# A change to a kernel

A Trainium2 kernel in Tile. Each change is traced through the code before it is run; then its result is given, and at the end why.

## The inputs

From the reference program:

~~~python
D_MODEL = 2048
BATCH = 1
SEQ = 256
DEPTH = 2
CTX_LEN = 256
GRID_W = 64
N_MOD = 6
NORM_EPS = 1e-6
NEG_INF = -1e30
ATTN_HEAD_DIM = 128
ATTN_Q_HEADS = (D_MODEL // 2) // ATTN_HEAD_DIM
ATTN_KV_HEADS = max(1, ATTN_Q_HEADS // 4)
ATTN_GROUP = ATTN_Q_HEADS // ATTN_KV_HEADS
WINDOW = 128
ATTN_BLOCK = 128
ROPE_THETA = 10000.0
GDN_HEAD_DIM = 128
GDN_HEADS = (D_MODEL // 2) // GDN_HEAD_DIM
GDN_CONV = 5
DELTA_CHUNK = 64
N_DIR = 2
FOURIER_GROUPS = 8
FOURIER_GROUP_DIM = D_MODEL // FOURIER_GROUPS
FFN_HIDDEN = -(-(8 * D_MODEL) // (3 * 256)) * 256
ATTN_W = ATTN_Q_HEADS * ATTN_HEAD_DIM
KV_W = ATTN_KV_HEADS * ATTN_HEAD_DIM
GDN_W = GDN_HEADS * GDN_HEAD_DIM
IN_SPLITS = (ATTN_W, KV_W, KV_W, 3 * GDN_W, GDN_W, N_DIR * GDN_HEADS, N_DIR * GDN_HEADS)
IN_WIDTH = sum(IN_SPLITS)
IN_OFFSETS = tuple(int(o) for o in np.cumsum(IN_SPLITS)[:-1])
MIX_WIDTH = ATTN_W + GDN_W
kernel_name = 'hybrid_swa_gdn_fourier_dit_trunk'
~~~

The reference program's inputs, by name, type and shape:

~~~text
x: float32 [1, 256, 2048]
c: float32 [1, 2048]
ctx: float32 [1, 256, 2048]
c_ctx: float32 [2048]
w_ada: float32 [2, 2048, 12288]
b_ada: float32 [2, 12288]
g_pre_mix: float32 [2, 2048]
g_post_mix: float32 [2, 2048]
g_pre_ffn: float32 [2, 2048]
g_post_ffn: float32 [2, 2048]
w_in: float32 [1, 2048, 5664]
w_conv: float32 [1, 5, 3072]
attn_sink: float32 [1, 8]
gdn_a_log: float32 [1, 2, 8]
gdn_dt_bias: float32 [1, 2, 8]
gdn_norm: float32 [1, 128]
w_out_mix: float32 [1, 2048, 2048]
w_fourier: float32 [1, 2048, 2048]
w_gate: float32 [2, 2048, 5632]
w_up: float32 [2, 2048, 5632]
w_down: float32 [2, 5632, 2048]
~~~

## The kernel

This version passes the check below. Parts that the changes do not touch are left out, as marked.

~~~python
import math
from contextlib import ExitStack
import numpy as np
import concourse.bass as bass
import concourse.tile as tile
from concourse import mybir
from concourse._compat import with_exitstack
F32 = mybir.dt.float32
F32R = mybir.dt.float32r
BF16 = mybir.dt.bfloat16
AF = mybir.ActivationFunctionType
ALU = mybir.AluOpType
AX = mybir.AxisListType
P = 128
D = 2048
KC = D // P
SEQ = 256
HID = 5632
NJ = HID // 512
JA = 6
EPS = 1e-6
HD = 128
NEG = -1.0e30
SQ = HD ** -0.5
AHEAD = 1
YS = 1.0
YF = 18
ORATE = 5.0
F0RATE = 3.9
FRATE = 0
F1RATE = 10.0
LD1 = 3
LD2 = 4
LD3 = 3.5
LD4 = 4.5
YSUB = 1.5
MAN = []
MAN2 = []
GATE = 0
PSPLIT = 0
NACT = 2
MSHARE = 1.0
MRATE = 4
WHO = "ddppdd" + "dgdgpd" * 4 + "dg"
PRE = 4
SK_EV = 2
SK_M = 2
SK_P = 3
def ada_split():
    return [(m, k) for k in range(KC) for m in range(2)], WHO
@with_exitstack
def trunk(ctx: ExitStack, tc: tile.TileContext, a: dict, dbg=None, stop=None):
    nc = tc.nc
    if dbg is None:
        dbg = lambda name, ap: None
    sb = ctx.enter_context(tc.tile_pool(name="sb", bufs=1))
    ps = ctx.enter_context(tc.tile_pool(name="ps", bufs=1, space=bass.MemoryType.PSUM))
    dr = ctx.enter_context(tc.tile_pool(name="dr", bufs=2, space=bass.MemoryType.DRAM))
    uid = [0]
    def T(shape, tag, bufs, dt=F32):
        uid[0] += 1
        return sb.tile(list(shape), dt, tag=tag, bufs=bufs, name=f"{tag}_{uid[0]}")
    def C(shape, name, dt=F32):
        return sb.tile(list(shape), dt, tag=name, bufs=1, name=name)
    def big(shape, dt=F32):
        return T(shape, "S16", 4, dt)
    def t4(shape, dt=F32):
        return T(shape, "T4", 2, dt)
    def kch(shape, dt=F32):
        return T(shape, "KCH", 2, dt)
    def ktok(shape, dt=F32):
        return T(shape, "KTOK", 1, dt)
    def vtok(shape, dt=F32):
        return T(shape, "VTOK", 1, dt)
    def zt(shape, dt=F32):
        return T(shape, "ZT", 4, dt)
    def at(shape, dt=F32):
        return T(shape, "A", 2, dt)
    def qch(shape, dt=F32):
        return T(shape, "QCH", 2, dt)
    def e2(shape, dt=F32):
        return T(shape, "E2", 3, dt)
    def c2(shape, dt=F32):
        return T(shape, "C2", 3, dt)
    def acc():
        uid[0] += 1
        return ps.tile([P, 512], F32, tag="acc", bufs=4, name=f"acc_{uid[0]}")
    def sm():
        uid[0] += 1
        return ps.tile([P, 512], F32, tag="sm", bufs=4, name=f"sm_{uid[0]}")
    clock = [0.0]
    def mm(out, l, r, start, stop):
        clock[0] += max(64, int(np.prod(r.shape[1:]))) * (4 if r.dtype == F32 else 1) / 2400.0
        nc.tensor.matmul(out, l, r, start=start, stop=stop)
    def col(n):
        return T([P, 8], "col", 10)[:, 0:n]
    V = nc.vector
    S = nc.scalar
    def split(hi, lo, src):
        S.activation(hi, src, AF.Copy)
        V.tensor_sub(lo, src, hi.bitcast(F32))
    pace = [0.0, 0.0]
    latest = []
    nload = [0]
    def every(us):
        pace[:] = [us, clock[0] + us]
    pool_share = [0, 0]
    ahead = []
    seq = []
    def load_w(src, n=1024):
        if not seq and not ahead:
            return load_w1(src, n)
        while seq and len(ahead) < 1 + AHEAD:
            ahead.append(load_w1(seq.pop(0)))
        return ahead.pop(0)
    def load_w1(src, n=1024):
        nload[0] += 1
        raw = T([P, 1024], "araw", 2) if not pace[0] and nload[0] % 5 > 2 else T([P, 1024], "raw", 3)
        nc.sync.dma_start(raw[:, :n], src)
        out = []
        for c in range(0, n, 512):
            w = min(512, n - c)
            hi = T([P, 512], "whi", 4, F32R)
            lo = T([P, 512], "wlo", 4, F32R)
            S.activation(hi[:, :w], raw[:, c:c + w], AF.Copy)
            pool_share[1] += pool_share[0]
            eng = V
            if pool_share[1] >= 1.0:
                pool_share[1] -= 1.0
                eng = nc.gpsimd
            eng.tensor_sub(lo[:, :w], raw[:, c:c + w], hi[:, :w].bitcast(F32))
# ... lines 132 to 134 left out
    ident = C([P, P], "ident")
# ... lines 136 to 162 left out
    gains = C([P, 4, 2, KC], "gains")
# ... lines 164 to 168 left out
    dy = dr.tile([2, 2, 8, 4, 32, 32], F32, tag="dy", name="dy", bufs=1)
# ... lines 170 to 176 left out
    nc.gpsimd.dma_start(gnorm, a["gnorm"])
    def bcast_cols(dst, cols):
        n = len(cols)
        for q in range(0, n, 4):
            p = sm()
            m = min(4, n - q)
            for i in range(m):
                mm(p[:, i * P:(i + 1) * P], cols[q + i].to_broadcast([P, P]), ident, True, True)
            S.activation(dst(q, m), p[:, 0:m * P], AF.Copy)
# ... lines 186 to 190 left out
    bcast_cols(lambda q, m: ccb[q // 8][:, (q % 8) * P:(q % 8 + m) * P],
               [c2c[:, k, 1:2] for k in range(KC)])
    def ada_dot(w, rows, dst, junk):
        V.scalar_tensor_tensor(out=junk, in0=w, scalar=1.0, in1=rows, op0=ALU.mult,
                               op1=ALU.mult, accum_out=dst)
# ... lines 196 to 215 left out
    def bg(n):
        for _ in range(n):
            if ada_n[0] < 320:
                next(ada_it)
                ada_n[0] += 1
    def ada_until(mods):
        bg(max(0, 32 * mods - ada_n[0]))
    def rstd(ssq, n, dim):
        r = col(n)
        v = col(n)
        V.tensor_scalar(v, ssq, 1.0 / dim, EPS, ALU.mult, ALU.add)
        S.activation(r, v, AF.Sqrt)
        V.reciprocal(r, r)
        q = col(n)
        V.tensor_tensor(out=q, in0=r, in1=r, op=ALU.mult)
        V.tensor_tensor(out=q, in0=q, in1=v, op=ALU.mult)
        V.tensor_scalar(q, q, -0.5, 1.5, ALU.mult, ALU.add)
        V.tensor_tensor(out=r, in0=r, in1=q, op=ALU.mult)
        return r
# ... lines 235 to 240 left out
    def sraw():
        tag, n = (("araw", 2), ("OG", 2), ("ZT", 4))[nraw[0] % 3]
        nraw[0] += 1
        return T([P, 1024], tag, n)
# ... lines 245 to 283 left out
        src = (xt, ct)[i // 2][:, i % 2]
        nc.sync.dma_start(src, (a["x"], a["ctx"])[i // 2][i % 2])
        S.activation(kch([P, D], BF16), src, AF.Square, accum_out=ssq[:, i:i + 1])
    r0 = rstd(ssq, 4, D)
    dg = c2([P, 2, 2, P])
# ... lines 289 to 293 left out
        for i, src in enumerate((ct, xt)):
# ... lines 295 to 298 left out
    hT = [[big([P, KC, SEQ], F32R) for _ in range(2)] for _ in range(2)]
    def mod_h(scale, shift, src, hi, lo, eng=V):
        S.activation(hi, src, AF.Identity, scale=scale, bias=shift)
        tmp = T([P, 256], "K1", 3)
        eng.tensor_scalar(tmp, src, scale, shift, ALU.mult, ALU.add)
        eng.tensor_sub(lo, tmp, hi.bitcast(F32))
    def mm3(out, w, wsl, s, k, first, last, off):
        wh, wl = w
        o = out[:, off:off + 256]
        mm(o, wh[:, wsl], hT[s][0][:, k, :], first, False)
        mm(o, wl[:, wsl], hT[s][0][:, k, :], False, False)
        mm(o, wh[:, wsl], hT[s][1][:, k, :], False, last)
    def mm3w(out, w, wsl, k, first, last):
        mm3(out, w, wsl, 1, k, first, False, 0)
        mm3(out, w, wsl, 0, k, False, last, 256)
# ... lines 314 to 316 left out
    def mod_k(k):
        V.tensor_tensor(out=mk[:, k], in0=aacc[:, k, :, :, 0], in1=aacc[:, k, :, :, 1], op=ALU.add)
        V.tensor_tensor(out=mk[:, k], in0=mk[:, k], in1=bada[:, 0, 0:2, k:k + 1].to_broadcast([P, 2, 2]), op=ALU.add)
        V.tensor_scalar(sc1[:, k], mk[:, k, 1], 1.0, gains[:, 0, 0, k:k + 1], ALU.add, ALU.mult)
        for s in range(2):
            mod_h(sc1[:, k, s:s + 1], mk[:, k, 0, s:s + 1], xnT[k // 2][:, k % 2, (1 - s) * 256:(2 - s) * 256],
                  hT[s][0][:, k], hT[s][1][:, k], nc.gpsimd)
    wk = {}
    def proj_k(k):
        w = wk.pop(k)
        for b in range(4):
            mm3w(p0[b], w[0], slice(b * P, (b + 1) * P), k, k == 0, k == KC - 1)
        mm3(p0q, w[1], slice(0, P), 0, k, k == 0, False, 0)
        mm3(p0q, w[1], slice(P, 2 * P), 0, k, False, k == KC - 1, 256)
        mm3w(pab[0:32], w[1], slice(2 * P, 2 * P + 32), k, k == 0, k == KC - 1)
# ... lines 332 to 354 left out
        V.tensor_tensor(out=l, in0=x, in1=l, op=ALU.subtract)
        V.tensor_scalar(l, l, -1e-3, 1e-3, ALU.max, ALU.min)
        V.scalar_tensor_tensor(out=y, in0=l, scalar=1.0, in1=y, op0=ALU.add, op1=ALU.mult)
# ... lines 358 to 365 left out
    V.tensor_tensor(out=zz[:, 0], in0=pv[:, :, 0:16],
                    in1=smallr[:, 0:1, :].to_broadcast([P, 4, 16]), op=ALU.add)
# ... lines 368 to 370 left out
    V.tensor_tensor(out=za, in0=za, in1=zz, op=ALU.min)
    za = exp_fine(za, [P, 2, 4, 16])
    S.activation(za, za, AF.Ln, bias=1.0)
    V.scalar_tensor_tensor(out=zz, in0=zz, scalar=0.0, in1=za, op0=ALU.max, op1=ALU.add)
    ea = exp_fine(smallr[:, 1, :], [P, 16])
    gg = C([P, 4, 8, 2], "gg")
    V.scalar_tensor_tensor(out=gg.rearrange("p c h d -> p c (h d)"), in0=zz[:, 0], scalar=-1.0,
                           in1=ea.unsqueeze(1).to_broadcast([P, 4, 16]), op0=ALU.mult, op1=ALU.mult)
# ... lines 379 to 386 left out
    for d in range(2):
        gd = T([P, 32], "gd", 2)
        V.tensor_copy(gd.rearrange("p (c h) -> p c h", c=4), gg[:, :, :, d])
        mm(pgc[:, d * 32:(d + 1) * 32], tri[:, d, :], gd, True, True)
        mm(pgc[:, 64 + d * 32:96 + d * 32], ones, gd, True, True)
        V.tensor_copy(gc[:, :, :, d], pgc[:, d * 32:(d + 1) * 32].rearrange("p (c h) -> p c h", c=4))
        V.tensor_copy(gl[:, :, :, d], pgc[:, 64 + d * 32:96 + d * 32].rearrange("p (c h) -> p c h", c=4))
    V.scalar_tensor_tensor(out=lbmg.rearrange("p c h d -> p c (h d)"), in0=zz[:, 1], scalar=-1.0,
                           in1=gc.rearrange("p c h d -> p c (h d)"), op0=ALU.mult, op1=ALU.subtract)
    S.activation(egc, gc, AF.Exp)
    S.activation(egl, gl, AF.Exp)
    def conv_silu(p, blk, dst, n):
        ca = c2([P, n, 256])
        pv = p[:, 0:n * 256].rearrange("p (s t) -> p s t", s=n)
        S.activation(ca, pv, AF.Copy, scale=wconv[:, blk, 2:3])
        for j in (0, 1, 3, 4):
            o = j - 2
            lo, hi = max(0, -o), min(256, 256 - o)
            V.scalar_tensor_tensor(out=ca[:, :, lo:hi], in0=pv[:, :, lo + o:hi + o],
                                   scalar=wconv[:, blk, j:j + 1], in1=ca[:, :, lo:hi],
                                   op0=ALU.mult, op1=ALU.add)
        S.activation(dst, ca.rearrange("p s t -> p (s t)"), AF.Silu)
    ogdn = [None, None]
    heads = {}
    lens = C([P, 4, 2, 6], "lens")
    fins_left = {g: 6 for g in range(4)}
    dK = dr.tile([4, P, 2, 512], F32, tag="dK", name="dK", bufs=1)
    dKt = dr.tile([4, P, 2, 512], F32, tag="dKt", name="dKt", bufs=1)
    dVt = dr.tile([4, P, 2, 512], F32, tag="dVt", name="dVt", bufs=1)
    dQ = dr.tile([4, P, 2, 256], F32, tag="dQ", name="dQ", bufs=1)
    def turn(src, dst):
        p = sm()
        for c in range(4):
            nc.tensor.transpose(p[:, c * P:(c + 1) * P], src[:, c * P:(c + 1) * P], ident)
        S.activation(dst, p, AF.Copy)
        return dst
    def fin_k(g, hh, p, H=None):
        kc = e2([P, 512]) if H is None else H["K"][:, hh]
        conv_silu(p, 8 + 2 * g + hh, kc, 2)
        if H is None:
            S.dma_start(dK[g][:, hh], kc)
        yield YF
        kt = turn(kc, e2([P, 512]) if H is None else H["Kt"][:, hh].rearrange("p c f -> p (c f)"))
        if H is None:
            S.dma_start(dKt[g][:, hh], kt)
        sq = c2([P, 4, HD])
        kv_ = kt.rearrange("p (c f) -> p c f", c=4)
        V.tensor_tensor(out=sq, in0=kv_, in1=kv_, op=ALU.mult)
        V.tensor_reduce(out=lens[:, g, hh, 0:4], in_=sq, op=ALU.add, axis=AX.X)
        fins_left[g] -= 1
    def fin_v(g, hh, p, H=None):
        vc = e2([P, 512]) if H is None else H["V"][:, hh]
        conv_silu(p, 16 + 2 * g + hh, vc, 2)
        yield YF
        if H is None:
            S.dma_start(dVt[g][:, hh], turn(vc, e2([P, 512])))
        else:
            turn(vc, H["Vt"][:, hh].rearrange("p c f -> p (c f)"))
        fins_left[g] -= 1
    def fin_q(g, hh, p, H=None):
        qc = c2([P, 256]) if H is None else H["Q"][:, hh]
        conv_silu(p, 2 * g + hh, qc, 1)
        if H is None:
            S.dma_start(dQ[g][:, hh], qc)
        yield YF
        sq = T([P, 256], "K1", 3)
        V.tensor_tensor(out=sq, in0=qc, in1=qc, op=ALU.mult)
        yield 3
        pq = sm()
        for c in range(2):
            mm(pq[:, c:c + 1], sq[:, c * P:(c + 1) * P], ones[:, 0:1], True, True)
        V.tensor_copy(lens[:, g, hh, 4:6], pq[:, 0:2])
        fins_left[g] -= 1
    todo = []
    done = set()
    def add(gen, name=None):
        todo.append([gen, clock[0], name])
    def step():
        while pace[0] and pace[1] <= clock[0]:
            pace[1] += pace[0]
            bg(1)
        for t in list(todo):
            if t[1] <= clock[0]:
                d = next(t[0], None)
                if d is None:
                    todo.remove(t)
                    done.add(t[2])
                else:
                    t[1] = clock[0] + d * YS
    def drain(name=None):
        while todo and (name is None or name not in done):
            clock[0] = max(clock[0], min(t[1] for t in todo))
            step()
    def gdn_proj(g):
        for fin, base, n in ((fin_k, 8, 2), (fin_v, 16, 2), (fin_q, 0, 1)):
            for hh in range(2):
                p = acc()
                for hf in range(2):
                    w = load_w(a["w_gdn"][base + 2 * g + hh, hf])
                    for kk in range(8):
                        k = hf * 8 + kk
                        sl = slice(kk % 4 * P, (kk % 4 + 1) * P)
                        if n == 2:
                            mm3w(p, w[kk // 4], sl, k, k == 0, k == KC - 1)
                        else:
                            mm3(p, w[kk // 4], sl, 0, k, k == 0, k == KC - 1, 0)
                        step()
                add(fin(g, hh, p))
        add(gdn_a(g), f"a{g}")
        add(gdn_b(g), f"b{g}")
    def bl(i, n=32):
        return slice(n * i, n * i + n)
    def gdn_a(g):
        while fins_left[g] or (g > 0 and f"a{g - 1}" not in done) or (g > 1 and f"b{g - 2}" not in done):
            yield 1
        if g == 0:
            K, Q = H["K"], H["Q"]
        else:
            K, Q = kch([P, 2, 512]), qch([P, 2, 256])
            S.dma_start(K, dK[g])
            S.dma_start(Q, dQ[g])
        hs = slice(2 * g, 2 * g + 2)
        gs = T([P, 128], "gsc", 2)
        off = [0]
        def sc_(*shape):
            n = int(np.prod(shape))
            v = gs[:, off[0]:off[0] + n]
            off[0] += n
            if len(shape) == 2:
                return v.rearrange("p (c h) -> p c h", c=shape[0])
            return v.rearrange("p (c h d) -> p c h d", c=shape[0], h=shape[1])
# ... lines 518 to 523 left out
        S.activation(rk, lk, AF.Exp, scale=-0.5)
        S.activation(nk, lk[:, 2:4], AF.Exp, scale=0.5)
        S.activation(rq, lq, AF.Exp, scale=-0.5)
# ... lines 527 to 533 left out
        V.tensor_tensor(out=so2, in0=nk, in1=rq, op=ALU.mult)
# ... lines 535 to 538 left out
        V.tensor_tensor(out=dvs, in0=B, in1=gl[:, :, hs, :], op=ALU.add)
        S.activation(dvs, dvs, AF.Exp)
        prow = sm()
        for c in range(4):
            nc.tensor.transpose(prow[0:4, c * P:(c + 1) * P], R[:, c].rearrange("p h d -> p (h d)"), ident)
        split(rowhl[0:4], rowhl[32:36], prow[0:4, :])
        yield 3
        Z = [zt([P, 4, 2, P]) for _ in range(2)]
        Zv = [Z[d].rearrange("p c h f -> p (c h) f") for d in range(2)]
        A = at([P, 2, 2, 2, P])
        for hh in range(2):
            pg = sm()
            for c in range(4):
                cs = slice(c * P, (c + 1) * P)
                mm(pg[:, cs], K[:, hh, cs], K[:, hh, cs], True, True)
            pk = sm()
            for c in range(2):
                mm(pk[:, c * P:(c + 1) * P], K[:, hh, 256 + c * P:256 + (c + 1) * P],
                   Q[:, hh, c * P:(c + 1) * P], True, True)
            for d in range(2):
                q = hh * 2 + d
                pe = sm()
                mm(pe, selr[:, q, :], rowhl, True, False)
                for c in range(4):
                    mm(pe[:, c * P:(c + 1) * P], identb, maskd[d], False, c == 3)
                E = e2([P, 4, P])
# ... lines 565 to 576 left out
        dz = dr.tile([2, 8, 4, 32, 32], F32, tag="dz", name=f"dz{g}")
        S.dma_start(dz.rearrange("d e b r c -> (b r) (d e) c"), Zc.rearrange("p d e c -> p (d e) c"))
        YZ = t4([P, 4, 16, 16])
# ... lines 580 to 587 left out
        V.tensor_tensor(out=Zc.rearrange("p d e c -> p (d e) c"), in0=Zc.rearrange("p d e c -> p (d e) c"),
                        in1=off16.unsqueeze(1).to_broadcast([P, 16, 32]), op=ALU.mult)
        yield LD2
        Y = Y2[:, 0]
# ... lines 592 to 606 left out
    def gdn_b(g):
        while f"a{g}" not in done or (g > 0 and f"b{g - 1}" not in done):
            yield 1
        H = heads[g]
# ... lines 611 to 613 left out
        YD = t4([P, 2, 2, 8, 32])
# ... lines 615 to 704 left out
        St = T([P, 4, HD], "St", 1)
        for t in range(4):
# ... lines 707 to 759 left out
            yield 2
    def proj(warr, npair, lhs, tiles):
        out = {t: acc() for t in tiles}
        for kp in range(npair):
            for kk, (wh, wl) in enumerate(load_w(warr[kp])):
                k = 2 * kp + kk
                for t in tiles:
                    h, l = lhs(k, t)
                    mm(out[t], h, wh, k == 0, False)
                    mm(out[t], h, wl, False, False)
                    mm(out[t], l, wh, False, k == 2 * npair - 1)
                    step()
        return out
    def lhs_x(k, t):
        return tuple(hT[0][i][:, k, t * P:(t + 1) * P] for i in range(2))
    def lhs_kv(k, t):
        s, u = (1, t) if t < 2 else (0, t - 2)
        return tuple(hT[s][i][:, k, u * P:(u + 1) * P] for i in range(2))
    rope = C([P, 2, 3, 64], "rope")
    nc.gpsimd.dma_start(rope, a["k_rope"])
    def do_rope(dst, src, nh, t):
        sv = src.rearrange("p (h f) -> p h f", f=64)
        dv_ = dst.rearrange("p (h f) -> p h f", f=64)
        tmp = e2([P, nh * 2, 64])
        V.tensor_tensor(out=dv_, in0=sv, in1=rope[:, t, 0:1, :].to_broadcast([P, nh * 2, 64]), op=ALU.mult)
        V.tensor_tensor(out=tmp[:, 0::2], in0=sv[:, 1::2], in1=rope[:, t, 1:2, :].to_broadcast([P, nh, 64]), op=ALU.mult)
        V.tensor_tensor(out=tmp[:, 1::2], in0=sv[:, 0::2], in1=rope[:, t, 2:3, :].to_broadcast([P, nh, 64]), op=ALU.mult)
        V.tensor_tensor(out=dv_, in0=dv_, in1=tmp, op=ALU.add)
    dq = dr.tile([2, P, 4, 256], F32, tag="dq", name="dq", bufs=1)
    dk = dr.tile([P, 2, 4, P], F32, tag="dk", name="dk", bufs=1)
    dvv = dr.tile([P, 4, 256], F32, tag="dv", name="dvv", bufs=1)
    dzs = dr.tile([2, 2, P, 512], F32, tag="dzs", name="dzs", bufs=1)
# ... lines 792 to 807 left out
    def fin_qr(kv, pq_):
        for t in range(2):
            qr = c2([P, 512])
            do_rope(qr, pq_[t], 4, t)
            yield 4
            p = sm()
            for h in range(4):
                nc.tensor.transpose(p[:, h * P:(h + 1) * P], qr[:, h * P:(h + 1) * P], ident)
            qs = c2([P, 4, P])
            S.activation(qs.rearrange("p h f -> p (h f)"), p, AF.Copy)
            nc.gpsimd.dma_start(dq[kv][:, :, t * P:(t + 1) * P], qs)
    def fin_z(hf, pz):
        for t in range(2):
            zs = c2([P, 512])
            S.activation(zs, pz[t], AF.Silu)
            nc.gpsimd.dma_start(dzs[hf, t], zs)
        yield 1
    att = {}
    def attend(kv):
        for hp in range(2):
# ... lines 828 to 836 left out
            for i in range(2):
                h = kv * 4 + hp * 2 + i
                for t in range(2):
# ... lines 840 to 855 left out
                    for c in range(4):
                        nc.tensor.transpose(p[:, c * P:(c + 1) * P], pr[:, c * P:(c + 1) * P], ident)
                    PT = e2([P, 4, P])
                    S.activation(PT.rearrange("p c f -> p (c f)"), p, AF.Copy)
                    yield 1
                    po = sm()
                    for c in range(4):
                        mm(po[:, 0:P], att["V"][:, c, kv * P:(kv + 1) * P], PT[:, c, :], c == 0, c == 3)
                    ts_ = slice(t * P, (t + 1) * P)
                    split(mrg[0][:, h, ts_], mrg[1][:, h, ts_], po[:, 0:P])
    H = dict(K=kch([P, 2, 512]), Kt=ktok([P, 2, 4, HD]), Vt=vtok([P, 2, 4, HD]), Q=qch([P, 2, 256]), V=zt([P, 2, 512]))
    heads[0] = H
# ... lines 868 to 871 left out
    add(gdn_b(0), "b0")
    every(MRATE)
    pool_share[0] = MSHARE
    seq.extend(a["w_att"][0, j] for j in range(8))
    for g in range(1, 4):
        seq.extend(a["w_gdn"][b + 2 * g + hh, hf] for b in (8, 16, 0) for hh in range(2) for hf in range(2))
    seq.extend(a["w_att"][i, j] for i in range(1, 5) for j in range(8))
    if MAN:
        man = tc.manual_schedule(engines={getattr(mybir.EngineType, e) for e in MAN})
        man.__enter__()
    add(fin_kv(proj(a["w_att"][0], 8, lhs_kv, range(4))), "kv")
    for g in range(1, 4):
        gdn_proj(g)
    for kv in range(2):
        add(fin_qr(kv, proj(a["w_att"][1 + kv], 8, lhs_x, range(2))), f"q{kv}")
    mrg = [big([P, KC, SEQ], F32R) for _ in range(2)]
    def attend_later(kv):
        while not {"b2", "kv", f"q{kv}"} <= done:
            yield 1
        if not att:
            att["kT"] = zt([P, 2, 512])
            nc.gpsimd.dma_start(att["kT"], dk.rearrange("p h c f -> p h (c f)"))
            att["V"] = zt([P, 4, 256])
            nc.gpsimd.dma_start(att["V"], dvv)
        yield from attend(kv)
    for kv in range(2):
        add(attend_later(kv))
    for hf in range(2):
        add(fin_z(hf, proj(a["w_att"][3 + hf], 8, lhs_x, range(2))))
    drain()
    if MAN:
        man.__exit__(None, None, None)
    if MAN2:
        ctx.enter_context(tc.manual_schedule(engines={getattr(mybir.EngineType, e) for e in MAN2}))
    for hf in range(2):
        zs = zt([P, 2, 4, HD])
        sz = col(8)
        for t in range(2):
            nc.gpsimd.dma_start(zs[:, t].rearrange("p h f -> p (h f)"), dzs[hf, t])
            o = ogdn[t][:, hf * 4:hf * 4 + 4]
            sq = e2([P, 4, HD])
            V.tensor_tensor(out=sq, in0=o, in1=o, op=ALU.mult)
            V.tensor_reduce(out=sz[:, t * 4:t * 4 + 4], in_=sq, op=ALU.add, axis=AX.X)
        rz = rstd(sz, 8, HD)
        for t in range(2):
            for h in range(4):
                V.scalar_tensor_tensor(out=zs[:, t, h], in0=ogdn[t][:, hf * 4 + h], scalar=rz[:, t * 4 + h:t * 4 + h + 1],
                                       in1=zs[:, t, h], op0=ALU.mult, op1=ALU.mult)
        for hp in range(2):
            p = sm()
            for i in range(2):
                for t in range(2):
                    nc.tensor.transpose(p[:, i * 256 + t * P:i * 256 + t * P + P], zs[:, t, hp * 2 + i], ident)
            h = 8 + hf * 4 + hp * 2
            hi = mrg[0][:, h:h + 2].rearrange("p h f -> p (h f)")
            lo = mrg[1][:, h:h + 2].rearrange("p h f -> p (h f)")
            S.activation(hi, p, AF.Copy, scale=gnorm)
            tmp = e2([P, 512])
            V.tensor_scalar_mul(tmp, p, gnorm)
            V.tensor_sub(lo, tmp, hi.bitcast(F32))
    dbg("mrg", mrg[0].bitcast(F32))
    if stop == "mrg":
        return
    def make_row(gate, gain):
        gcol = T([P, KC], "gcol", 1)
        V.tensor_tensor(out=gcol, in0=gate, in1=gain, op=ALU.mult)
        rows = [T([P, 1024], "OG", 2) for _ in range(2)]
        bcast_cols(lambda q, m: rows[q // 8][:, (q % 8) * P:(q % 8 + m) * P], [gcol[:, k:k + 1] for k in range(KC)])
        return rows
    def evac_y(pt, y, ssy, n, add, rows):
        for t, p in pt.items():
            dst = y[:, t, n * 512:(n + 1) * 512]
            if ssy is None:
                S.activation(dst, p, AF.Copy)
                continue
            src = p
            if add:
                V.tensor_tensor(out=dst, in0=p, in1=dst, op=ALU.add)
                src = dst
            S.activation(T([P, 512], "K1", 3, BF16), src, AF.Square, accum_out=ssy[:, t, n:n + 1])
            V.tensor_tensor(out=dst, in0=src, in1=rows[n // 2][:, (n % 2) * 512:(n % 2) * 512 + 512], op=ALU.mult)
    def out_proj(warr, npair, lhs, y, rows, add, x, mods, emit=None):
        ssy = T([P, 2, 4], "ssy", 2)
        sq = T([P, 2, 2], "s4", 2)
        for n in range(4):
            if n == 3:
                every(0)
                ada_until(mods)
                pool_share[0] = PSPLIT
            for tiles in (((0, 1),) if n < 3 else ((0,), (1,))):
                evac_y(proj(warr(n), npair, lhs, tiles), y, ssy, n, add, rows)
                if n < 3:
                    continue
                t = tiles[0]
                s1 = col(1)
                V.tensor_reduce(out=s1, in_=ssy[:, t], op=ALU.add, axis=AX.X)
                r = rstd(s1, 1, D)
                for h in range(2):
                    sl = slice(h * 1024, (h + 1) * 1024)
                    V.scalar_tensor_tensor(out=x[:, t, sl], in0=y[:, t, sl], scalar=r, in1=x[:, t, sl],
                                           op0=ALU.mult, op1=ALU.add)
                    if emit is None:
                        S.activation(y[:, t, sl], x[:, t, sl], AF.Square, accum_out=sq[:, t, h:h + 1])
                    else:
                        emit(t, sl)
        return sq
    def pre_norm(x, s4, l, m, gain):
        sc = T([P, KC], "psc", 1)
        V.scalar_tensor_tensor(out=sc, in0=mc[:, l, m + 1], scalar=1.0, in1=gain, op0=ALU.add, op1=ALU.mult)
        hi, lo = big([P, KC, SEQ], F32R), big([P, KC, SEQ], F32R)
        dg = T([P, 2, P], "K1", 3)
        def piece(t):
            s1 = col(1)
            V.tensor_reduce(out=s1, in_=s4[:, t], op=ALU.add, axis=AX.X)
            r = rstd(s1, 1, D)
            V.tensor_scalar_mul(dg[:, t], ident, r)
            ts_ = slice(t * P, (t + 1) * P)
            for k4 in range(KC // 4):
                p = sm()
                for i in range(4):
                    k = k4 * 4 + i
                    mm(p[:, i * P:(i + 1) * P], x[:, t, k * P:(k + 1) * P], dg[:, t], True, True)
                md = e2([P, 4, P])
                for i in range(4):
                    k = k4 * 4 + i
                    scale, shift, src = sc[:, k:k + 1], mc[:, l, m, k:k + 1], p[:, i * P:(i + 1) * P]
                    if i < NACT:
                        S.activation(md[:, i], src, AF.Identity, scale=scale, bias=shift)
                    else:
                        V.tensor_scalar(md[:, i], src, scale, shift, ALU.mult, ALU.add)
                ks = slice(k4 * 4, k4 * 4 + 4)
                S.activation(hi[:, ks, ts_], md, AF.Copy)
                V.tensor_sub(lo[:, ks, ts_], md, hi[:, ks, ts_].bitcast(F32))
        return hi, lo, piece
    def ffn(l, x, s4, y, rows_of, us, emit=None):
        hi, lo, piece = pre_norm(x, s4, l, 3, gains[:, 2, l])
        hsl = lambda k, t: (hi[:, k, t * P:(t + 1) * P], lo[:, k, t * P:(t + 1) * P])
        tags = [t4, t4, at, at, kch, kch, ktok, vtok, zt, zt, zt, zt]
        def fin_hid(sg, pu, hh, hl):
            hv = [c2([P, 512]) for t in range(2)]
            for t in range(2):
                V.tensor_tensor(out=hv[t], in0=sg[t], in1=pu[t], op=ALU.mult)
            yield 3
            for t in range(2):
                p = sm()
                for i in range(4):
                    nc.tensor.transpose(p[:, i * P:(i + 1) * P], hv[t][:, i * P:(i + 1) * P], ident)
                pv = p.rearrange("p (i f) -> p i f", i=4)
                S.activation(hh[:, :, t * P:(t + 1) * P], pv, AF.Copy)
                V.tensor_sub(hl[:, :, t * P:(t + 1) * P], pv, hh[:, :, t * P:(t + 1) * P].bitcast(F32))
        for part in range(2):
            js = list(range(JA)) if part == 0 else list(range(JA, NJ))
            hid = []
            for ji, j in enumerate(js):
                if j == 0:
                    pg = {}
                    for t in range(2):
                        piece(t)
                        pg.update(proj(a["w_gu"][l, 0, 0], 8, hsl, (t,)))
                    every(us)
                    pool_share[0] = 0.0
                else:
                    pg = proj(a["w_gu"][l, j, 0], 8, hsl, range(2))
                sg = []
                for t in range(2):
                    g_ = e2([P, 512])
                    S.activation(g_, pg[t], AF.Silu)
                    sg.append(g_)
                pu = proj(a["w_gu"][l, j, 1], 8, hsl, range(2))
                hid.append((tags[2 * ji]([P, 4, SEQ], F32R), tags[2 * ji + 1]([P, 4, SEQ], F32R)))
                add(fin_hid(sg, pu, *hid[-1]))
            def lhs_h(k, t):
                return tuple(hid[k // 4][i][:, k % 4, t * P:(t + 1) * P] for i in range(2))
            if part == 0:
                for n in range(4):
                    evac_y(proj(a["w_dn"][l, n, 0:2 * JA], 2 * JA, lhs_h, range(2)), y, None, n, False, None)
        return out_proj(lambda n: a["w_dn"][l, n, 2 * JA:], 2 * len(js), lhs_h, y, rows_of(), True, x, 6 if l == 0 else 10, emit)
    pool_share[0] = 0.0
    every(ORATE)
    ada_until(1)
    xr = big([P, 2, D])
    for t in range(2):
        nc.sync.dma_start(xr[:, t], a["x"][t])
    rows = make_row(mc[:, 0, 2], gains[:, 1, 0])
    yb = big([P, 2, D])
    lhs_m = lambda k, t: tuple(mrg[i][:, k, t * P:(t + 1) * P] for i in range(2))
    s4 = out_proj(lambda n: a["w_out"][n], 8, lhs_m, yb, rows, False, xr, 3)
    dbg("x1", xr)
    if stop == "x1":
        return
    def rows_0():
        ada_until(4)
        return make_row(mc[:, 0, 5], gains[:, 3, 0])
    s4 = ffn(0, xr, s4, yb, rows_0, F0RATE)
    dbg("x2", xr)
    if stop == "x2":
        return
    hi, lo, piece = pre_norm(xr, s4, 1, 0, gains[:, 0, 1])
    for t in range(2):
        piece(t)
    dft = []
    og = lambda shape, dt: T(shape, "OG", 2, dt)
    for f, n in ((og, 516), (og, 516), (e2, 512), (e2, 512), (c2, 512), (c2, 512)):
        dft.append(f([P, n], F32R))
    raw = T([P, 1024], "raw", 3)
    nc.sync.dma_start(raw[:, 0:516], a["k_dft_d"].rearrange("p k n -> p (k n)"))
    split(dft[0], dft[1], raw[:, 0:516])
    for i in range(2):
        raw = T([P, 1024], "raw", 3)
        nc.sync.dma_start(raw[:, 0:512], a["k_dft_l"][:, i].rearrange("p k n -> p (k n)"))
        split(dft[2 + 2 * i], dft[3 + 2 * i], raw[:, 0:512])
    ndl = [T([P, 512], "rw", 2, F32R) for _ in range(2)]
    for i in range(2):
        V.tensor_scalar_mul(ndl[i], dft[4 + i].bitcast(F32), -1.0)
    DD = [t.rearrange("p (k n) -> p k n", k=2) for t in dft[0:2]]
    CL = [t.rearrange("p (k n) -> p k n", k=2) for t in dft[2:4]]
    SL = [t.rearrange("p (k n) -> p k n", k=2) for t in dft[4:6]]
    NS = [t.rearrange("p (k n) -> p k n", k=2) for t in ndl]
    three = ((0, 0), (0, 1), (1, 0))
    yt = []
    hh_ = (hi, lo)
    for g2 in range(4):
        yh = (t4, t4, kch, kch)[g2]([P, 4, SEQ], F32R)
        yl = (at, at, ktok, vtok)[g2]([P, 4, SEQ], F32R)
        yt.append((yh, yl))
        for gi in range(2):
            g = g2 * 2 + gi
            ab_h, ab_l = zt([P, 2, 258], F32R), zt([P, 2, 258], F32R)
            for t in range(2):
                p = sm()
                i = 0
                for kc in range(2):
                    for x_, y_ in three:
                        mm(p[:, 0:258], hh_[x_][:, 2 * g + kc, t * P:(t + 1) * P], DD[y_][:, kc, :], i == 0, i == 5)
                        i += 1
                split(ab_h[:, t], ab_l[:, t], p[:, 0:258])
            ab = (ab_h, ab_l)
            p = sm()
            for st_ in range(2):
                i = 0
                for t in range(2):
                    for off, mat in ((0, CL), (129, NS if st_ == 0 else SL)):
                        for x_, y_ in three:
                            mm(p[:, st_ * 256:(st_ + 1) * 256], ab[x_][:, t, off + st_:off + st_ + P], mat[y_][:, t, :],
                               i == 0, i == 11)
                            i += 1
            split(yh[:, 2 * gi:2 * gi + 2].rearrange("p h f -> p (h f)"),
                  yl[:, 2 * gi:2 * gi + 2].rearrange("p h f -> p (h f)"), p)
    every(FRATE)
    pool_share[0] = 0.0
    ada_until(7)
    rows = make_row(mc[:, 1, 2], gains[:, 1, 1])
    lhs_f = lambda k, t: tuple(yt[k // 4][i][:, k % 4, t * P:(t + 1) * P] for i in range(2))
    s4 = out_proj(lambda n: a["w_four"][n], 8, lhs_f, yb, rows, False, xr, 9)
    dbg("x3", xr)
    if stop == "x3":
        return
    def rows_1():
        ada_until(10)
        return make_row(mc[:, 1, 5], gains[:, 3, 1])
    ffn(1, xr, s4, yb, rows_1, F1RATE, emit=lambda t, sl: nc.sync.dma_start(a["out"][t][:, sl], xr[:, t, sl]))
def consts():
    f = np.float32
    k = {}
    k["k_ident"] = np.eye(P, dtype=f)
    i = np.arange(P)
    up = (i[:, None] <= i[None, :]).astype(f)
    k["k_tri"] = np.ascontiguousarray(np.stack([up, up.T], 1))
    sel = np.zeros((36, 4, P), f)
    for q in range(4):
        sel[q, q] = sel[32 + q, q] = 1
    k["k_sel"] = sel
    off = np.zeros((4, 2, 16, 2, 16), f)
    off[:, 0, :, 1] = 1
    k["k_off16"] = off.reshape(P, 32)
    inv = 10000.0 ** (-np.arange(32, dtype=np.float64) / 32)
    rows = np.repeat(np.arange(SEQ // 64), 64)
    cols = np.tile(np.arange(64), SEQ // 64)
    ang = np.concatenate([rows[:, None] * inv, cols[:, None] * inv], -1)
    cs, sn = np.cos(ang), np.sin(ang)
    rope = np.stack([cs, -sn, sn], 0).reshape(3, 2, P, 64).transpose(2, 1, 0, 3)
    k["k_rope"] = np.ascontiguousarray(rope).astype(f)
    d = np.arange(256)
    m = np.arange(129)
    ph = 2 * np.pi * ((d[:, None] * m[None, :]) % 256) / 256
    C_, S_ = np.cos(ph), np.sin(ph)
    S_[:, 0] = 0
    S_[:, 128] = 0
    dd = np.concatenate([C_, S_], 1).reshape(2, P, 258).transpose(1, 0, 2)
    k["k_dft_d"] = np.ascontiguousarray(dd).astype(f)
    ph = 2 * np.pi * ((d[:, None] * d[None, :]) % 256) / 256
    cl, sl = np.cos(ph) / 256, np.sin(ph) / 256
    dl = np.stack([cl, sl, -sl], 0).reshape(3, 2, P, 256).transpose(2, 0, 1, 3)
    k["k_dft_l"] = np.ascontiguousarray(dl).astype(f)
    return k
def prep(inp):
# ... lines 1168 to 1175 left out
    o["b_ada"] = c(g["b_ada"].reshape(2, 6, KC, P).transpose(3, 0, 1, 2))
    o["gains"] = c(np.stack([g["g_pre_mix"], g["g_post_mix"], g["g_pre_ffn"], g["g_post_ffn"]], 0)
                   .reshape(4, 2, KC, P).transpose(3, 0, 1, 2))
    wa = g["w_ada"].reshape(2, D, 6, KC, P)
    order, who = ada_split()
    pl, dl = [], []
    for (m, k), f in zip(order, who):
        blk = wa[0, :, m, k, :]
        if f == "p":
            pl.append(blk.reshape(2, 8, P, P).transpose(0, 2, 1, 3).reshape(2, P, 1024))
        else:
            dl.append(blk.T.reshape(P, 2, 1024).transpose(1, 0, 2))
    o["ada_p"] = c(np.stack(pl, 0))
    for l in range(2):
        for m in range(2 if l == 0 else 0, 6):
            for k in range(KC):
                dl.append(wa[l, :, m, k, :].T.reshape(P, 2, 1024).transpose(1, 0, 2))
    o["ada_d"] = c(np.stack(dl, 0))
    w = g["w_in"][0]
# ... lines 1195 to 1198 left out
    g0 = np.stack([g0[:, 1], g0[:, 2], g0[:, 0]], 1).reshape(D, 768)
    ab = w[:, 5632:5664].reshape(D, 2, 2, 8).transpose(0, 1, 3, 2).reshape(D, 32)
    o["w_g0"] = c(np.concatenate([g0, ab], 1).reshape(KC, P, 800))
    o["w_att"] = c(np.stack(blocks, 0).reshape(5, 8, 2, P, 512).transpose(0, 1, 3, 2, 4).reshape(5, 8, P, 1024))
    o["w_conv"] = c(g["w_conv"][0].reshape(5, 24, P).transpose(2, 1, 0))
# ... lines 1204 to 1206 left out
    def nk(wm, nn):
        kk = wm.shape[0] // 256
        return c(wm.reshape(kk, 2, P, nn, 512).transpose(3, 0, 2, 1, 4).reshape(nn, kk, P, 1024))
    o["w_out"] = nk(g["w_out_mix"][0], 4)
    wf = g["w_fourier"][0].reshape(8, 256, D)
    wf = np.concatenate([wf[:, :128], wf[:, :127:-1]], 1).reshape(D, D)
    o["w_four"] = nk(wf, 4)
    o["w_gu"] = c(np.stack([np.stack([nk(g["w_gate"][l], NJ), nk(g["w_up"][l], NJ)], 1) for l in range(2)], 0))
    o["w_dn"] = c(np.stack([nk(g["w_down"][l], 4) for l in range(2)], 0))
    return o
_INS = ['x', 'c', 'ctx', 'c_ctx', 'w_ada', 'b_ada', 'g_pre_mix', 'g_post_mix', 'g_pre_ffn', 'g_post_ffn',
        'w_in', 'w_conv', 'attn_sink', 'gdn_a_log', 'gdn_dt_bias', 'gdn_norm', 'w_out_mix', 'w_fourier',
        'w_gate', 'w_up', 'w_down']
def kernel(**inputs):
# ... lines 1221 to 1225 left out
    for n, v in arrays.items():
        a[n] = nc.dram_tensor(f"in_{n}", v.shape, mybir.dt.from_np(v.dtype), kind="ExternalInput").ap()
    a["out"] = nc.dram_tensor("out", (2, P, D), F32, kind="ExternalOutput").ap()
# ... lines 1229 to 1233 left out
~~~

## The check

Each version is built for the chip and then run in the instruction-level simulator with its race detector on. The run must end, and the outputs must be finite and agree with the reference within bounds. A version can fail by a data race, a semaphore race, a deadlock, NaN or inf, wrong values, a read of memory that it has not written, or a refusal by the build. The simulator fills memory that was never written with NaN and refuses most reads of bytes that still belong to an earlier tile. Tile gives a tile its slot at its first write; tiles of one tag take their slots in the order in which the code first writes them, while other ready work may be reordered; a deadlock over slots is found when the kernel is built.

## Change 1, to the kernel above

~~~diff
--- before.py
+++ after.py
@@ -26,7 +26,7 @@
 YS = 1.0
 YF = 18
 ORATE = 5.0
-F0RATE = 3.9
+F0RATE = 4.1
 FRATE = 0
 F1RATE = 10.0
 LD1 = 3
@@ -37,10 +37,14 @@
 MAN = []
 MAN2 = []
 GATE = 0
+YEV = 1.3
+YSQ = 2.0
+YH1 = 1.5
+YH2 = 3
 PSPLIT = 0
 NACT = 2
 MSHARE = 1.0
-MRATE = 4
+MRATE = 4.0
 WHO = "ddppdd" + "dgdgpd" * 4 + "dg"
 PRE = 4
 SK_EV = 2
@@ -474,6 +478,8 @@
                 else:
                     t[1] = clock[0] + d * YS
     def drain(name=None):
+        if name is not None and name in done:
+            return
         while todo and (name is None or name not in done):
             clock[0] = max(clock[0], min(t[1] for t in todo))
             step()
@@ -938,53 +944,69 @@
         rows = [T([P, 1024], "OG", 2) for _ in range(2)]
         bcast_cols(lambda q, m: rows[q // 8][:, (q % 8) * P:(q % 8 + m) * P], [gcol[:, k:k + 1] for k in range(KC)])
         return rows
-    def evac_y(pt, y, ssy, n, add, rows):
+    def evac_y(t, p, y, ssy, n, add_, rows):
+        dst = y[:, t, n * 512:(n + 1) * 512]
+        if ssy is None:
+            S.activation(dst, p, AF.Copy)
+            return
+        src = p
+        if add_:
+            V.tensor_tensor(out=dst, in0=p, in1=dst, op=ALU.add)
+            src = dst
+        S.activation(T([P, 512], "K1", 3, BF16), src, AF.Square, accum_out=ssy[:, t, n:n + 1])
+        V.tensor_tensor(out=dst, in0=src, in1=rows[n // 2][:, (n % 2) * 512:(n % 2) * 512 + 512], op=ALU.mult)
+    def fin_y(pt, *args):
+        yield YEV
         for t, p in pt.items():
-            dst = y[:, t, n * 512:(n + 1) * 512]
-            if ssy is None:
-                S.activation(dst, p, AF.Copy)
-                continue
-            src = p
-            if add:
-                V.tensor_tensor(out=dst, in0=p, in1=dst, op=ALU.add)
-                src = dst
-            S.activation(T([P, 512], "K1", 3, BF16), src, AF.Square, accum_out=ssy[:, t, n:n + 1])
-            V.tensor_tensor(out=dst, in0=src, in1=rows[n // 2][:, (n % 2) * 512:(n % 2) * 512 + 512], op=ALU.mult)
-    def out_proj(warr, npair, lhs, y, rows, add, x, mods, emit=None):
+            evac_y(t, p, *args)
+            yield 0.7
+    def out_proj(warr, npair, lhs, y, rows, add_, x, mods, emit=None):
         ssy = T([P, 2, 4], "ssy", 2)
-        sq = T([P, 2, 2], "s4", 2)
-        for n in range(4):
-            if n == 3:
-                every(0)
-                ada_until(mods)
-                pool_share[0] = PSPLIT
-            for tiles in (((0, 1),) if n < 3 else ((0,), (1,))):
-                evac_y(proj(warr(n), npair, lhs, tiles), y, ssy, n, add, rows)
-                if n < 3:
-                    continue
-                t = tiles[0]
-                s1 = col(1)
-                V.tensor_reduce(out=s1, in_=ssy[:, t], op=ALU.add, axis=AX.X)
-                r = rstd(s1, 1, D)
-                for h in range(2):
-                    sl = slice(h * 1024, (h + 1) * 1024)
-                    V.scalar_tensor_tensor(out=x[:, t, sl], in0=y[:, t, sl], scalar=r, in1=x[:, t, sl],
-                                           op0=ALU.mult, op1=ALU.add)
-                    if emit is None:
-                        S.activation(y[:, t, sl], x[:, t, sl], AF.Square, accum_out=sq[:, t, h:h + 1])
-                    else:
-                        emit(t, sl)
-        return sq
-    def pre_norm(x, s4, l, m, gain):
+        dg = T([P, 4, P], "St", 1)
+        def tail(t, p):
+            yield 0.3
+            evac_y(t, p, y, ssy, 3, add_, rows)
+            yield 1.0
+            s1 = col(1)
+            V.tensor_reduce(out=s1, in_=ssy[:, t], op=ALU.add, axis=AX.X)
+            r = rstd(s1, 1, D)
+            sq = col(2)
+            for h in range(2):
+                sl = slice(h * 1024, (h + 1) * 1024)
+                V.scalar_tensor_tensor(out=x[:, t, sl], in0=y[:, t, sl], scalar=r, in1=x[:, t, sl],
+                                       op0=ALU.mult, op1=ALU.add)
+                if emit is None:
+                    S.activation(y[:, t, sl], x[:, t, sl], AF.Square, accum_out=sq[:, h:h + 1])
+                else:
+                    emit(t, sl)
+            if emit is not None:
+                return
+            yield YSQ
+            s1 = col(1)
+            V.tensor_reduce(out=s1, in_=sq, op=ALU.add, axis=AX.X)
+            r = rstd(s1, 1, D)
+            V.tensor_scalar_mul(dg[:, t], ident, r)
+            yield 0.5
+        for n in range(3):
+            add(fin_y(proj(warr(n), npair, lhs, range(2)), y, ssy, n, add_, rows), f"y{n}")
+        every(0)
+        ada_until(mods)
+        pool_share[0] = PSPLIT
+        for t in range(2):
+            p = proj(warr(3), npair, lhs, (t,))
+            for n in range(3):
+                drain(f"y{n}")
+            add(tail(t, p[t]), f"tail{t}")
+        for n in range(3):
+            done.discard(f"y{n}")
+        return dg
+    def pre_norm(x, dg, l, m, gain):
         sc = T([P, KC], "psc", 1)
         V.scalar_tensor_tensor(out=sc, in0=mc[:, l, m + 1], scalar=1.0, in1=gain, op0=ALU.add, op1=ALU.mult)
         hi, lo = big([P, KC, SEQ], F32R), big([P, KC, SEQ], F32R)
-        dg = T([P, 2, P], "K1", 3)
         def piece(t):
-            s1 = col(1)
-            V.tensor_reduce(out=s1, in_=s4[:, t], op=ALU.add, axis=AX.X)
-            r = rstd(s1, 1, D)
-            V.tensor_scalar_mul(dg[:, t], ident, r)
+            drain(f"tail{t}")
+            done.discard(f"tail{t}")
             ts_ = slice(t * P, (t + 1) * P)
             for k4 in range(KC // 4):
                 p = sm()
@@ -1002,16 +1024,23 @@
                 ks = slice(k4 * 4, k4 * 4 + 4)
                 S.activation(hi[:, ks, ts_], md, AF.Copy)
                 V.tensor_sub(lo[:, ks, ts_], md, hi[:, ks, ts_].bitcast(F32))
-        return hi, lo, piece
-    def ffn(l, x, s4, y, rows_of, us, emit=None):
-        hi, lo, piece = pre_norm(x, s4, l, 3, gains[:, 2, l])
-        hsl = lambda k, t: (hi[:, k, t * P:(t + 1) * P], lo[:, k, t * P:(t + 1) * P])
+                yield
+        made = [[piece(t), 0] for t in range(2)]
+        def hsl(k, t):
+            while made[t][1] < min(KC, (k // 4 + 2) * 4):
+                next(made[t][0])
+                made[t][1] += 4
+            return hi[:, k, t * P:(t + 1) * P], lo[:, k, t * P:(t + 1) * P]
+        return hsl
+    def ffn(l, x, dg, y, rows_of, us, emit=None):
+        hsl = pre_norm(x, dg, l, 3, gains[:, 2, l])
         tags = [t4, t4, at, at, kch, kch, ktok, vtok, zt, zt, zt, zt]
         def fin_hid(sg, pu, hh, hl):
+            yield YH1
             hv = [c2([P, 512]) for t in range(2)]
             for t in range(2):
                 V.tensor_tensor(out=hv[t], in0=sg[t], in1=pu[t], op=ALU.mult)
-            yield 3
+            yield YH2
             for t in range(2):
                 p = sm()
                 for i in range(4):
@@ -1026,7 +1055,6 @@
                 if j == 0:
                     pg = {}
                     for t in range(2):
-                        piece(t)
                         pg.update(proj(a["w_gu"][l, 0, 0], 8, hsl, (t,)))
                     every(us)
                     pool_share[0] = 0.0
@@ -1039,13 +1067,17 @@
                     sg.append(g_)
                 pu = proj(a["w_gu"][l, j, 1], 8, hsl, range(2))
                 hid.append((tags[2 * ji]([P, 4, SEQ], F32R), tags[2 * ji + 1]([P, 4, SEQ], F32R)))
-                add(fin_hid(sg, pu, *hid[-1]))
+                add(fin_hid(sg, pu, *hid[-1]), f"hid{j}")
             def lhs_h(k, t):
+                drain(f"hid{js[k // 4]}")
                 return tuple(hid[k // 4][i][:, k % 4, t * P:(t + 1) * P] for i in range(2))
             if part == 0:
                 for n in range(4):
-                    evac_y(proj(a["w_dn"][l, n, 0:2 * JA], 2 * JA, lhs_h, range(2)), y, None, n, False, None)
-        return out_proj(lambda n: a["w_dn"][l, n, 2 * JA:], 2 * len(js), lhs_h, y, rows_of(), True, x, 6 if l == 0 else 10, emit)
+                    add(fin_y(proj(a["w_dn"][l, n, 0:2 * JA], 2 * JA, lhs_h, range(2)), y, None, n, False, None))
+        r = out_proj(lambda n: a["w_dn"][l, n, 2 * JA:], 2 * len(js), lhs_h, y, rows_of(), True, x, 6 if l == 0 else 10, emit)
+        for j in range(NJ):
+            done.discard(f"hid{j}")
+        return r
     pool_share[0] = 0.0
     every(ORATE)
     ada_until(1)
@@ -1055,20 +1087,31 @@
     rows = make_row(mc[:, 0, 2], gains[:, 1, 0])
     yb = big([P, 2, D])
     lhs_m = lambda k, t: tuple(mrg[i][:, k, t * P:(t + 1) * P] for i in range(2))
-    s4 = out_proj(lambda n: a["w_out"][n], 8, lhs_m, yb, rows, False, xr, 3)
+    for n in range(5):
+        seq.extend(a["w_out"][min(n, 3), j] for j in range(8))
+    for l in range(2):
+        if l == 1:
+            for n in range(5):
+                seq.extend(a["w_four"][min(n, 3), j] for j in range(8))
+        for j in range(NJ):
+            for i in (0, 0, 1) if j == 0 else (0, 1):
+                seq.extend(a["w_gu"][l, j, i, q] for q in range(8))
+            if j == JA - 1:
+                seq.extend(a["w_dn"][l, n, q] for n in range(4) for q in range(2 * JA))
+        for n in range(5):
+            seq.extend(a["w_dn"][l, min(n, 3), q] for q in range(2 * JA, 2 * NJ))
+    dg = out_proj(lambda n: a["w_out"][n], 8, lhs_m, yb, rows, False, xr, 3)
     dbg("x1", xr)
     if stop == "x1":
         return
     def rows_0():
         ada_until(4)
         return make_row(mc[:, 0, 5], gains[:, 3, 0])
-    s4 = ffn(0, xr, s4, yb, rows_0, F0RATE)
+    dg = ffn(0, xr, dg, yb, rows_0, F0RATE)
     dbg("x2", xr)
     if stop == "x2":
         return
-    hi, lo, piece = pre_norm(xr, s4, 1, 0, gains[:, 0, 1])
-    for t in range(2):
-        piece(t)
+    hsl = pre_norm(xr, dg, 1, 0, gains[:, 0, 1])
     dft = []
     og = lambda shape, dt: T(shape, "OG", 2, dt)
     for f, n in ((og, 516), (og, 516), (e2, 512), (e2, 512), (c2, 512), (c2, 512)):
@@ -1089,47 +1132,54 @@
     NS = [t.rearrange("p (k n) -> p k n", k=2) for t in ndl]
     three = ((0, 0), (0, 1), (1, 0))
     yt = []
-    hh_ = (hi, lo)
-    for g2 in range(4):
-        yh = (t4, t4, kch, kch)[g2]([P, 4, SEQ], F32R)
-        yl = (at, at, ktok, vtok)[g2]([P, 4, SEQ], F32R)
-        yt.append((yh, yl))
-        for gi in range(2):
-            g = g2 * 2 + gi
-            ab_h, ab_l = zt([P, 2, 258], F32R), zt([P, 2, 258], F32R)
+    abs_ = {}
+    def over_d(g):
+        ab = abs_[g] = [zt([P, 2, 258], F32R) for _ in range(2)]
+        for t in range(2):
+            p = sm()
+            i = 0
+            for kc in range(2):
+                src = hsl(2 * g + kc, t)
+                for x_, y_ in three:
+                    mm(p[:, 0:258], src[x_], DD[y_][:, kc, :], i == 0, i == 5)
+                    i += 1
+            split(ab[0][:, t], ab[1][:, t], p[:, 0:258])
+    def over_l(g):
+        ab = abs_.pop(g)
+        p = sm()
+        for st_ in range(2):
+            i = 0
             for t in range(2):
-                p = sm()
-                i = 0
-                for kc in range(2):
+                for off, mat in ((0, CL), (129, NS if st_ == 0 else SL)):
                     for x_, y_ in three:
-                        mm(p[:, 0:258], hh_[x_][:, 2 * g + kc, t * P:(t + 1) * P], DD[y_][:, kc, :], i == 0, i == 5)
+                        mm(p[:, st_ * 256:(st_ + 1) * 256], ab[x_][:, t, off + st_:off + st_ + P], mat[y_][:, t, :],
+                           i == 0, i == 11)
                         i += 1
-                split(ab_h[:, t], ab_l[:, t], p[:, 0:258])
-            ab = (ab_h, ab_l)
-            p = sm()
-            for st_ in range(2):
-                i = 0
-                for t in range(2):
-                    for off, mat in ((0, CL), (129, NS if st_ == 0 else SL)):
-                        for x_, y_ in three:
-                            mm(p[:, st_ * 256:(st_ + 1) * 256], ab[x_][:, t, off + st_:off + st_ + P], mat[y_][:, t, :],
-                               i == 0, i == 11)
-                            i += 1
-            split(yh[:, 2 * gi:2 * gi + 2].rearrange("p h f -> p (h f)"),
-                  yl[:, 2 * gi:2 * gi + 2].rearrange("p h f -> p (h f)"), p)
+        yh, yl = yt[g // 2]
+        gi = g % 2
+        split(yh[:, 2 * gi:2 * gi + 2].rearrange("p h f -> p (h f)"),
+              yl[:, 2 * gi:2 * gi + 2].rearrange("p h f -> p (h f)"), p)
+    for g in range(9):
+        if g < 8:
+            if g % 2 == 0:
+                yt.append(((t4, t4, kch, kch)[g // 2]([P, 4, SEQ], F32R), (at, at, ktok, vtok)[g // 2]([P, 4, SEQ], F32R)))
+            over_d(g)
+        if g > 0:
+            over_l(g - 1)
     every(FRATE)
     pool_share[0] = 0.0
     ada_until(7)
     rows = make_row(mc[:, 1, 2], gains[:, 1, 1])
     lhs_f = lambda k, t: tuple(yt[k // 4][i][:, k % 4, t * P:(t + 1) * P] for i in range(2))
-    s4 = out_proj(lambda n: a["w_four"][n], 8, lhs_f, yb, rows, False, xr, 9)
+    dg = out_proj(lambda n: a["w_four"][n], 8, lhs_f, yb, rows, False, xr, 9)
     dbg("x3", xr)
     if stop == "x3":
         return
     def rows_1():
         ada_until(10)
         return make_row(mc[:, 1, 5], gains[:, 3, 1])
-    ffn(1, xr, s4, yb, rows_1, F1RATE, emit=lambda t, sl: nc.sync.dma_start(a["out"][t][:, sl], xr[:, t, sl]))
+    ffn(1, xr, dg, yb, rows_1, F1RATE, emit=lambda t, sl: nc.sync.dma_start(a["out"][t][:, sl], xr[:, t, sl]))
+    drain()
 def consts():
     f = np.float32
     k = {}
~~~

### Trace

**Step 1. Hunks in order.**
- Constants: `F0RATE` 4.1, `MRATE` 4.0, and new `YEV`, `YSQ`, `YH1`, `YH2`.
- `drain`: returns early when the name is already in `done`.
- `evac_y` handles one tile. The new generator `fin_y` delays it, so `acc` banks are read later.
- `out_proj`: named generators `y0..y2`, `tail0`, `tail1`. `dg` moves from tag K1 to tag St (1 buffer), and `sq` becomes a `col`.
- `pre_norm`: `piece` is a generator pulled by `hsl`. It touches `sm`, `e2` and S16.
- `ffn`: named `hid{j}`, a delay before `fin_hid`, and `lhs_h` drains.
- Main: `seq` is filled for all remaining weights.
- Fourier: `over_d`/`over_l` are skewed by one over tag ZT, with lazy `hsl`. A final `drain()` is added.

**Step 2. Does the weight order match?** Once `seq` is nonempty, `load_w` ignores `src`, so order is everything. `out_proj` calls `proj` for n=0,1,2 and then n=3 twice. `min(n, 3)` for n in 0..4 gives 0,1,2,3,3, with 8 loads each. In `ffn`, j=0 calls gate twice (t=0, t=1) and then up, and the list has `(0, 0, 1)`. For j=1..5 it is gate, up. After j=5 come `w_dn` n=0..3 with q=0..11, which is `2 * JA`=12 pairs. j=6..10 follow, then n=0,1,2,3,3 with q=12..21, ten loads against `2 * len(js)`=10. `w_four` stands before layer 1. The order matches. The earlier list feeds kv (8), three `gdn_proj` calls (12 each) and `w_att` 1..4 (32), so `ahead` is empty on entry.

**Step 3. Weight slots.** At pair i, `ahead` holds load i and load i+1 is written. Each load takes 2 `whi` and 2 `wlo`, so two loads fill the 4 buffers. Load i+1 reuses the slots of load i-1, whose matmuls are already written in the code. One load stays in `ahead` through the Fourier stage, where nothing printed uses these tags.

**Step 4. Names and `done`.** Could a stale name skip a drain? `y{n}` is discarded at the end of `out_proj`, `tail{t}` in `piece`, and `hid{j}` at the end of `ffn`. Both pieces run each time, so the next `tail0` is fresh. Parameter `add` was renamed `add_`, so `add(fin_y(...))` reaches the scheduler function. `fin_y(pt, y, ssy, n, add_, rows)` unpacks into `evac_y(t, p, y, ssy, n, add_, rows)`, which is the right order. The printed generators queued in these phases do not call `drain`. `hsl` and `lhs_h` call it from the `proj` body, or `hsl` from `over_d`, so `step` is not re-entered.

**Step 5. `hsl` trips.** At k=0 the bound is min(16, 8)=8, so two `next` calls. k=4 gives 12, k=8 gives 16, and k=12 stays at 16. There are four calls for four `k4` blocks, so StopIteration is not reached. Blocks 0..3 always precede their use. In `over_d`, thresholds change only at k=2g for even g, before the first matmul into `p`.

**Step 6. `out_proj` dataflow.** `tail(0)` is added after `y0`,`y1`,`y2` are drained, so `ssy[:, t, 0:3]` and those parts of y exist. `evac_y` with n=3 writes the last quarter. Then come `s1`, `r`, the x update, and `sq[:, 0:1]`, `sq[:, 1:2]`. The reduce over `[P,2]` gives the same sum as before. `dg[:, t]` is written before `piece(t)` reads it, because `drain(f"tail{t}")` finishes the generator. In layer 1's `ffn` the tail returns at `emit`. `dg` is then never written or read, and the final `drain()` emits both halves of the output.

**Step 7. Part-0 down projection.** Unnamed `fin_y` copies into y, and `y0` of part 1 later adds to it. Could the copy come late? It needs about 2.7 us of `clock`. Part 1 begins with gate j=6, whose first proj is 96 matmuls at 512/2400=0.213 us, about 20 us. The copy is written first.

**Step 8. `hid` tiles.** `fin_hid` waits 1.5, then 3. `lhs_h` drains `hid{js[k // 4]}` before reading; `js` and `hid` belong to the current part. `sg` takes 2 of 3 `e2`, read 1.5 after pu, long before the next `sg`. `md` shares `e2` only during j=0's gate, before any `sg`. Each `acc` pair is read before the pair after next wants its bank.

**Step 9. Pending `tail1` against the Fourier constants.** After `ffn(0)`, `tail1` has been added but not stepped. `dft[0]`,`dft[1]` then take tag OG (2 buffers), which holds `rows`. `tail1` still has to read `rows[1]` in `evac_y`. Is this a deadlock? `dft[0]` takes the slot of `rows[0]`, whose last reader (`y1`) is drained. `dft[1]` must wait until `tail1`'s multiply releases `rows[1]`. That multiply needs the `acc` result, `yb`, a K1 buffer and earlier weights, and later parts need `col`. None of these depends on `dft`, and no OG tile is first written in `tail1`. The write in `split` is blocked, while the ready tail work may be placed ahead of it. The matmuls of `over_d(0)` at t=0 wait on `dft[1]` and hold `sm`, but `tail1` uses no `sm`. There is no cycle, only a dependence on reordering.

**Step 10. Fourier slots.** `dft` holds 2 of 3 `e2`. `md` now allocates beside them, one at a time, each freed by its hi/lo writes, so the third slot suffices. ZT: `over_d(g)` takes two beside the two of g-1, four in all. `over_l(g-1)` is written before `over_d(g+1)`. `yt[g // 2]` is appended at even g before `over_l(g)`, and g=8 runs only `over_l(7)`. `over_l` starts each half-bank group after the previous one ends, so the clear of written-bits harms no open sum. The Trainium skill states that such a clear covers bits and not data, so the st_=0 half stays readable.

**Step 11. Remaining tags.** St: gdn's state is finished by `drain()`, and each later `dg` is first written after the previous pieces. S16: xr, yb, hi, lo make four, and hi is first written after the last `mrg` or old-hi reader. psc has one buffer, and all eight pieces are written before the next `sc`. `ada_until(3/6/9)` still runs before `sc` reads `mc`. `ada_units` and `ada_strip` are left out, so their buffers are not judged. Matmul operands and engines keep their kinds: `dg` is F32 against F32 x, and `col` accumulators are in SBUF.

**Step 12. Weighing.** No certain fault was found. The riskiest access is `tail1`'s read of `rows[1]` after `dft[1]` has asked for an OG slot. It closes because nothing in `evac_y(t, p, y, ssy, 3, add_, rows)` depends on `dft`, so ready work can go first. The forecast is a pass, with a slot deadlock as the residual danger.

Verdict before the run: it passes the check (chance of passing: 79 in 100).

### Result

The version passed the check.

## Why change 1 passed

A near version produced NaN or inf:

~~~text
NonfiniteError: dzs_1779 has 65536 nan elements, 100%
~~~

From that version to this one:

~~~diff
--- before.py
+++ after.py
@@ -479,5 +479,5 @@
                     t[1] = clock[0] + d * YS
     def drain(name=None):
-        if name in done:
+        if name is not None and name in done:
             return
         while todo and (name is None or name not in done):
~~~

`step` runs `done.add(t[2])` for every finished generator, and for an unnamed one `t[2]` is `None`. `gdn_proj` adds its `fin(g, hh, p)` unnamed, and `gdn_a` waits for `fins_left[g]`. So `None` is in `done` long before the bare `drain()` that follows the `fin_z` loop.

With `if name in done:` that `drain()` returns at once. The second `fin_z` was added immediately before it, with no `step` between. Its `nc.gpsimd.dma_start(dzs[hf, t], zs)` is therefore not yet emitted when the merge loop reads `dzs[hf, t]` for hf=1.

The message fits: 65536 = 128 × 512, exactly one `dzs[hf, t]` slice, and 100% NaN is the simulator's fill of memory never written. The slice is likely `dzs[1, 0]`, the first such read; the message gives no indices. `fin_z` for hf=0 had the steps of the next `proj` to run in.

`name is not None and` keeps a bare `drain()` looping until `todo` is empty, while named drains still return early. The kernel before the change had no early return, only the `while` test with `name is None or`. The rule, that code emitted after a read cannot supply it, comes from the code; the message confirms the unwritten slice. The final `drain()` depends on the same guard (that effect not run).

On a chip. No chip run of this version is shown, and a pass in the simulator leaves that open.

The trace in hindsight. One clause is false: step 6 says that the final `drain()` emits both halves of the output. In layer 1's `ffn`, `tail0` waits only 0.3 and 1.0 of `clock`, while the `proj` for t=1 runs 60 matmuls of 0.213, about 12.8, so its `step` calls emit the t=0 half. Only `tail1`, with the t=1 half, is left to the final `drain()`. No step asks whether `None` enters `done`, the point the near version turns on. Step 1 lists the early return without its `None` condition, step 4 checks only the names `y{n}`, `tail{t}` and `hid{j}`, and steps 6 and 11 rely on a bare `drain()` emptying `todo` without quoting the guard. The slot and ordering work in steps 2, 3, 5, 9 and 10 recounts correctly. The pass settles step 9's doubt: the build found no slot cycle between `dft[1]` and the pending `tail1`. Step 11 left the buffers of `ada_units` and `ada_strip` open; the pass shows no fault from them in the check.

To carry over. When a drain-by-name helper gains an early return on a set of finished names, check what unnamed work puts in that set. Then check that the call without a name still empties the queue before the first read of what the queued work writes.
